# A change to a kernel

A Trainium2 kernel in raw Bass. Each change is traced through the code before it is run; then its result is given, and at the end why.

## The inputs

From the reference program:

~~~python
D_MODEL = 2048
BATCH = 1
SEQ = 128
DEPTH = 1
DEC_BATCH = 1
DEC_SEQ = 256
PAST_LEN = 128
GRID_W = 64
HEAD_DIM = 128
D_MIX = D_MODEL
D_ATTN = D_MIX // 2
D_CONV = D_MIX - D_ATTN
N_HEADS = D_ATTN // HEAD_DIM
N_KV_HEADS = 2
GQA_GROUP = N_HEADS // N_KV_HEADS
D_KV = N_KV_HEADS * HEAD_DIM
CONV_WIDTH = 3
N_EXPERTS = 16
EC_CAPACITY_FACTOR = 2
D_FF_EXPERT = D_MODEL // 2
Q_BLOCK = 128
ROPE_THETA = 10000.0
RMS_EPS = 1e-6
D_IN_PROJ = D_ATTN + 2 * D_KV + 3 * D_CONV
N_MOD = 6
kernel_name = "hybrid_attn_shortconv_ec_moe_dit_step"
_drawn_inputs = setup_inputs
def setup_inputs(seed: int = 0) -> dict:
    key = jax.random.key(seed)
    ks = jax.random.split(key, 24)
    f32 = jnp.float32
    nrm = lambda k, shape, s: jax.random.normal(k, shape, f32) * s
    d_in_s = D_MODEL ** -0.5
    return {
        "x_prompt": nrm(ks[0], (BATCH, SEQ, D_MODEL), 1.0),
        "x_sample": nrm(ks[1], (DEC_BATCH, DEC_SEQ, D_MODEL), 1.0),
        "cache_k": nrm(ks[2], (DEC_BATCH, DEPTH, PAST_LEN, N_KV_HEADS, HEAD_DIM), 1.0),
        "cache_v": nrm(ks[3], (DEC_BATCH, DEPTH, PAST_LEN, N_KV_HEADS, HEAD_DIM), 1.0),
        "c": nrm(ks[4], (DEC_BATCH, D_MODEL), 1.0),
        "c_ctx": nrm(ks[5], (D_MODEL,), 1.0),
        "w_ada": nrm(ks[6], (DEPTH, D_MODEL, N_MOD * D_MODEL), 0.5 * d_in_s),
        "b_ada": nrm(ks[7], (DEPTH, N_MOD * D_MODEL), 0.02),
        "g_norm1": 1.0 + nrm(ks[8], (DEPTH, D_MODEL), 0.02),
        "w_in": nrm(ks[9], (DEPTH, D_MODEL, D_IN_PROJ), d_in_s),
        "g_q": 1.0 + nrm(ks[10], (DEPTH, HEAD_DIM), 0.02),
        "g_k": 1.0 + nrm(ks[11], (DEPTH, HEAD_DIM), 0.02),
        "conv_w": nrm(ks[12], (DEPTH, CONV_WIDTH, D_CONV), CONV_WIDTH ** -0.5),
        "g_attn_out": 1.0 + nrm(ks[13], (DEPTH, D_ATTN), 0.02),
        "g_conv_out": 1.0 + nrm(ks[14], (DEPTH, D_CONV), 0.02),
        "w_out": nrm(ks[15], (DEPTH, D_MIX, D_MODEL), D_MIX ** -0.5),
        "g_norm2": 1.0 + nrm(ks[16], (DEPTH, D_MODEL), 0.02),
        "w_router": nrm(ks[17], (DEPTH, D_MODEL, N_EXPERTS), d_in_s),
        "w_gate": nrm(ks[18], (DEPTH, N_EXPERTS, D_MODEL, D_FF_EXPERT), d_in_s),
        "w_up": nrm(ks[19], (DEPTH, N_EXPERTS, D_MODEL, D_FF_EXPERT), d_in_s),
        "w_down": nrm(ks[20], (DEPTH, N_EXPERTS, D_FF_EXPERT, D_MODEL), D_FF_EXPERT ** -0.5),
    }
def setup_inputs(seed=0):
    import zlib
    import numpy as np
    out = dict(_drawn_inputs(seed))
    spreads = {}
    factors = {'g_norm1': 2.997, 'g_q': 8.0, 'g_attn_out': 8.0, 'g_conv_out': 8.0, 'g_norm2': 8.0}
    for name, (base, spread) in spreads.items():
        noise = np.random.default_rng([zlib.crc32(name.encode()), seed]).standard_normal(out[name].shape)
        drawn = base * np.exp(spread * noise) if base else spread * noise
        out[name] = __import__('jax').numpy.asarray(drawn.astype(out[name].dtype))
    for name, factor in factors.items():
        out[name] = (out[name] * factor).astype(out[name].dtype)
    return out
~~~

## The kernel

This version passes the check below. Parts that the changes do not touch are left out, as marked.

~~~python
from contextlib import ExitStack
import numpy as np
import concourse.bass as bass
from concourse import mybir
F32 = mybir.dt.float32
F32R = mybir.dt.float32r
ALU = mybir.AluOpType
ACT = mybir.ActivationFunctionType
AX_X = mybir.AxisListType.X
P = 128
D = 2048
KC = D // P
T_CTX, T_LAT = 128, 256
T = T_CTX + T_LAT
NT = T // P
HD = 128
NH, NKV = 8, 2
GROUP = NH // NKV
D_ATTN = NH * HD
D_CONV = D - D_ATTN
AC = D_ATTN // P
CCH = D_CONV // P
D_KV = NKV * HD
N_MOD = 6
NE = 16
FF = D // 2
FC = FF // P
CAP_CTX, CAP_LAT = 2 * T_CTX // NE, 2 * T_LAT // NE
CAP = CAP_CTX + CAP_LAT
PAIRS = NE // 2
ES = 64
# ... lines 32 to 35 left out
SCALE = HD ** -0.5
SLOT = 4096
BLK = 512
UC = 256
UNIT = 8 * UC
RAW = 3
# ... lines 42 to 54 stand in the diff
PER_PAIR = 2 * len(MATS)
RING = 8
WIDE = RING // 2
# ... lines 58 to 65 stand in the diff
    with ExitStack() as ctx:
        def sb(name, shape):
            return ctx.enter_context(nc.sbuf_tensor(name, shape, F32))
        def sem(name):
            return ctx.enter_context(nc.semaphore(name))
# ... lines 71 to 73 left out
        ring = sb("ring", [P, RING, SLOT])
        res = sb("res", [P, KC * T])
        hid_at = here()
        hid = sb("hid", [P, KC * T])
# ... lines 78 to 94 left out
        xT = res[:, :].rearrange("p (k t) -> p k t", k=KC)
        hT = hid[:, :].rearrange("p (k t) -> p k t", k=KC)
        mixT = mix[:, :].rearrange("p (k t) -> p k t", k=KC)
        x_rows = mix[:, :].rearrange("p (n d) -> p n d", n=NT)
        h2_rows = x_rows
# ... lines 100 to 130 left out
        ssum = [late[:, 2 * T:3 * T], late[:, 3 * T:4 * T]]
# ... lines 132 to 146 stand in the diff
        ones = early[:, 32 * KC + KC * NE:32 * KC + KC * NE + P]
        rope = early[:, 32 * KC + KC * NE + P:]
# ... lines 149 to 151 left out
        wr_gain3 = [w.rearrange("p (k e) -> p k e", k=KC) for w in wr_gain]
        shift_prod = mod_rows[0][:, 0:KC * NE]
        shift_sum = mod_rows[0][:, KC * NE:KC * NE + NT * NE].rearrange("p (t e) -> p t e", t=NT)
        vecT = sb("vecT", [P, V_ALL])
        biasT = sb("biasT", [P, N_MOD * KC])
# ... lines 157 to 164 stand in the diff
            assert moe_at[0] <= KC * T
            return hid[:, moe_at[0] - n:moe_at[0]]
# ... lines 167 to 174 stand in the diff
        x_in = [sem(f"x_in{n}") for n in range(NT)]
# ... lines 176 to 178 left out
        hi_ready, lo_ready, unit_used = sem("hi_ready"), sem("lo_ready"), sem("unit_used")
        h_hi, h_parts_ready = sem("h_hi"), sem("h_parts_ready")
        normed, mix_hi, mix_pool = sem("normed"), sem("mix_hi"), sem("mix_pool")
        ada_landed = [sem("ada_landed0"), sem("ada_landed1")]
# ... lines 183 to 193 stand in the diff
        conv_acc, conv_out = sem("conv_acc"), sem("conv_out")
# ... lines 195 to 198 left out
        csq_ready, csq_added = sem("csq_ready"), sem("csq_added")
# ... lines 200 to 211 stand in the diff
        last_turned, last_out = sem("last_turned"), sem("last_out")
# ... lines 213 to 223 left out
        U_QKV = 2 * o_b // UC
        U_CONV = 2 * 3 * D_CONV // UC
        U_OUT = 2 * D // UC
        U_ALL = U_QKV + U_CONV + U_OUT
        OUT_UNITS = [(0, 0), (1, 0), (0, 1), (1, 1)] + [(b, half) for b in range(2, U_OUT // 2) for half in range(2)]
# ... lines 229 to 234 left out
            def link(self, ins):
                self.n += 1
                ins.then_inc(self.s, 1)
                self.eng.wait_ge(self.s, self.n)
        block = ctx.enter_context(nc.Block())
        @block.sync
        def _(sp):
# ... lines 242 to 251 left out
            def unit_load(u, src, half, col, more=0):
                if u >= RAW:
                    sp.wait_ge(lo_ready, more + (u - RAW + 1))
                elif u == RAW - 1:
                    sp.wait_ge(w_used, N_ADA1 - 2)
                elif u == 0:
# ... lines 258 to 268 stand in the diff
                what, e = MATS[q // 2]
                part, slot = q % 2, WIDE_AT[q % WIDE]
                if what == "d":
                    src = down_rows[bass.ds(pair * 2 * FF + e * FF + part * BLK, BLK), :].rearrange("(p j) n -> p j n", j=4)
                else:
                    src = (gate_rows if what == "g" else up_rows)[bass.ds(pair * 2 * D + e * D + part * 1024, 1024), :]\
                        .rearrange("(p k) n -> p k n", k=8)
                rows = src.shape[1]
                dst = ring[:, slot:slot + 2, :].rearrange("p s n -> p (s n)").rearrange("p (k n) -> p k n", k=rows)
                lo, hi = (0, rows) if sub is None else (sub * rows // 2, (sub + 1) * rows // 2)
                sp.dma_start(dst[:, lo:hi, :], src[:, lo:hi, :]).then_inc(moe_landed[q % WIDE], 16)
            def last_down_load(q, sub):
                e, part, slot = MATS[q // 2][1], q % 2 * 2 + sub, WIDE_AT[q % WIDE] + sub
                for half in range(2):
                    first = (PAIRS - 1) * 2 * FF + e * FF + half * BLK
                    src = down_rows[first:first + BLK, part * BLK:(part + 1) * BLK].rearrange("(p j) n -> p j n", j=4)
                    dst = ring[:, slot, half * 4 * BLK:(half + 1) * 4 * BLK].rearrange("p (j n) -> p j n", j=4)
                    sp.dma_start(dst, src).then_inc(last_landed[part], 16)
            sp.wait_ge(unit_used, U_QKV + U_CONV)
            for slot in FIRST_LOADS:
                if slot == 7:
# ... lines 290 to 304 stand in the diff
            for j, used in ((0, 1), (1, 2)):
                sp.wait_ge(moe_used, LAST + used)
                expert_load(PAIRS - 1, j + WIDE)
            for j, used in ((2, 3), (3, 4)):
                sp.wait_ge(moe_used, LAST + used)
# ... lines 310 to 325 left out
        def _(pool):
# ... lines 327 to 329 left out
            def ada_load(m, k, j):
                pool.wait_ge(ada_free, k + (KC * (m - 2) + 1))
                pool.dma_start(ada_buf[j], ada_rows[bass.ds(k * P, P), m * D:(m + 1) * D]).then_inc(ada_landed[j], 16)
            for m in range(2, N_MOD):
                with pool.Fori(0, KC // 2 if m < N_MOD - 1 else KC // 2 - 1) as i:
                    for j in range(2):
                        ada_load(m, 2 * i + j, j)
# ... lines 337 to 354 stand in the diff
                return nc.tensor.matmul(out, lhsT, rhs, start=start, stop=stop, skip_group_check=True)
            pe.wait_ge(small_in, 16 * 11)
            nc.tensor.transpose(bank[1][:, 0:V_ALL], vec_rows, ident[0:V_ALL, 0:V_ALL])
            nc.tensor.transpose(bank[2][:, 0:N_MOD * KC], bias_rows, ident[0:N_MOD * KC, 0:N_MOD * KC]).then_inc(vec_turned, 1)
            def turn_groups(groups, src, banks, done, free):
                for g in groups:
                    free(g)
                    for j in range(4):
                        last = nc.tensor.transpose(banks[g % len(banks)][:, j * P:(j + 1) * P], src(g, j), ident[:, :])
                    last.then_inc(done, 1)
# ... lines 365 to 392 left out
            def event(n):
                m, k = 2 + n // (KC + 1), n % (KC + 1)
                if k < KC:
                    t = KC * (m - 2) + k
                    if k == 0 and m > 2:
                        pe.wait_ge(mod_read, m)
                    pe.wait_ge(ada_landed[t % 2], 16 * (t // 2 + 1))
                    ada(bank[0], k, ada_buf[t % 2], k == 0).then_inc(ada_free, 1)
                else:
                    pe.wait_ge(mod_rows_out, m + 1)
                    turn_mod(bank[0], mod_rows[0])
# ... lines 404 to 477 left out
            def half_chunk(u, j, half, values, ready=None, out=None):
                out = out or 1 + j
                for kk in range(8):
                    k = 8 * half + kk
                    if ready:
                        ready(k)
                    for wp, hh in THREE:
                        last = mm(bank[out][:, 0:T], weights_tile(u, kk, j, wp), values(hh, k),
                                  k == 0 and wp + hh == 0, k == KC - 1 and wp == 1)
                return last
# ... lines 488 to 521 left out
            for n in range(4):
# ... lines 523 to 525 left out
                for j in range(2):
# ... lines 527 to 529 left out
                    if j == 1:
                        last.then_inc(unit_used, 1)
                    elif half:
                        last.then_inc(out_acc, 1)
# ... lines 534 to 597 stand in the diff
                    k = 4 * q + kk
# ... lines 599 to 634 left out
            def turn_act(i, e):
                pe.wait_ge(act_ready, 2 * i + (e + 1))
                for j in range(4):
                    last = nc.tensor.transpose(bank[4][:, j * P:(j + 1) * P], act[:, j * P:(j + 1) * P], ident[:, :])
# ... lines 639 to 646 stand in the diff
                    part, slot = q % 2, WIDE_AT[q % WIDE]
# ... lines 648 to 655 stand in the diff
                        pe.wait_ge(act_ready, 2 * i + e)
# ... lines 657 to 663 stand in the diff
                            pe.wait_ge(y_out, 2 * i + e)
                        turn_act(i, e)
                    if last_pair and what == "d":
                        for sub in range(2):
# ... lines 668 to 670 left out
                            down_block(slot + sub, e, block, out).then_inc(moe_used, 1)
                            if e == 1:
                                if block:
# ... lines 674 to 680 stand in the diff
                        for sub in range(2):
                            if first and q < 2:
                                for quarter in ([0, 1], [2], [3], [])[2 * q + sub]:
                                    gather_quarter(quarter)
# ... lines 685 to 692 stand in the diff
                            pe.wait_ge(y_out, 2 * i)
                        else:
                            pe.wait_ge(mod_read, N_MOD)
# ... lines 696 to 727 left out
        def _(act_e):
            a = act_e
            def copy(out, in_):
# ... lines 731 to 737 stand in the diff
            a.dma_start(vec_rows[V_TAP:V_ALL, :], conv_w[0].rearrange("w (k p) -> (w k) p", p=P)).then_inc(small_in, 16)
            a.dma_start(bias_rows, b_ada[0].rearrange("(k p) -> k p", p=P)).then_inc(small_in, 16)
# ... lines 740 to 768 left out
            for k in range(1, KC, 2):
# ... lines 770 to 776 left out
                copy(hp[:, 0, k, :], xhatT[:, k, :]).then_inc(h_hi, 1)
# ... lines 778 to 780 left out
# ... lines 781 to 786 stand in the diff
# ... lines 787 to 869 left out
            def sq2_chunk(c):
# ... lines 871 to 873 left out
                nc.scalar.activation(sq2[c % 2], xT[:, c, :], ACT.Square).then_inc(sq2_ready, 1)
            for s in range(1, U_OUT + 1):
                if 1 < s < U_OUT - 1:
# ... lines 877 to 907 stand in the diff
# ... lines 908 to 916 left out
            def round_of(i, first=False, last_pair=False):
                silu(i, 0, first)
                for e in range(2):
                    a.wait_ge(give_turned, 2 * i + (e + 1))
                    copy(giveT[e], bank[2 + e][:, 0:T]).then_inc(giveT_ready, 1)
# ... lines 922 to 934 stand in the diff
            round_of(PAIRS - 1, last_pair=True)
            for q in range(4):
                a.wait_ge(moe_used, LAST + 13 + q)
# ... lines 938 to 945 left out
        def _(v):
# ... lines 947 to 957 left out
            for k in range(KC):
                v.wait_ge(sq_ready, k + 1)
                if k == 0:
                    copy(ssum1, sq1[0]).then_inc(sq_added, 1)
                else:
# ... lines 963 to 973 stand in the diff
            for k in range(KC):
                last = tt(xhatT[:, k, :], xT[:, k, :], ssum1, ALU.mult)
# ... lines 976 to 1041 left out
            def after_events(lo, hi):
                for n in range(lo, min(hi, EVENTS_FRONT)):
# ... lines 1044 to 1049 stand in the diff
            for u in range(U_QKV):
# ... lines 1051 to 1163 left out
            def sq2_add(c):
                v.wait_ge(sq2_ready, c + 1)
                if c:
                    v.wait_ge(sq2_added, c)
                tt(ssum2, ssum2, sq2[c % 2], ALU.add).then_inc(sq2_added, 1)
# ... lines 1169 to 1174 stand in the diff
                    ch.link(tt(shift_prod.rearrange("p (k e) -> p k e", k=KC), wr,
                               mod3[:, 3 * KC:4 * KC, n:n + 1].to_broadcast([P, KC, NE]), ALU.mult))
                    ch.link(nc.vector.tensor_reduce(shift_sum[:, n, :], shift_prod.rearrange("p (k e) -> p e k", k=KC), AX_X, ALU.add))
                copy(shift_sum[:, 2, :], shift_sum[:, 1, :]).then_inc(router_ready, 1)
            for s in range(1, U_OUT + 1):
# ... lines 1180 to 1187 left out
                for c in DRAINED[s - 1]:
                    if c < KC - 2:
# ... lines 1190 to 1243 stand in the diff
                tt(give[:, :, 0:2 * ES].rearrange("p t (e s) -> p t e s", e=2), by_tile,
# ... lines 1245 to 1254 stand in the diff
                               ALU.mult, ALU.add)
                last.then_inc(added, 1)
            def round_of(i, first=False, last_pair=False):
                for e in range(2):
# ... lines 1259 to 1262 left out
                    if e == 0:
                        if not first:
                            for k in range(KC):
                                v.wait_ge(sent, 16 * i + (k - 15))
                                add(k, 4 + k % 4)
                        if not last_pair:
# ... lines 1269 to 1283 stand in the diff
                round_of(i)
# ... lines 1285 to 1289 left out
def constants():
    out = np.zeros((P, C_ALL), np.float32)
    out[:, C_ID:C_ID + P] = np.eye(P, dtype=np.float32)
    half = HD // 2
# ... lines 1294 to 1297 left out
    for n in range(T_LAT // P):
        rows = ang[n * P:(n + 1) * P]
# ... lines 1300 to 1306 stand in the diff
_OUTS = [(1, T_CTX, D), (1, T_LAT, D), (1, 1, T_CTX, NKV, HD), (1, 1, T_CTX, NKV, HD)]
# ... lines 1308 to 1321 left out
~~~

## The check

Each version is built for the chip and then run in the instruction-level simulator with its race detector on. The run must end, and the outputs must be finite and agree with the reference within bounds. A version can fail by a data race, a semaphore race, a deadlock, NaN or inf, wrong values, a read of memory that it has not written, or a refusal by the build. The simulator fills memory that was never written with NaN and refuses most reads of bytes that still belong to an earlier tile.

## Change 1, to the kernel above

~~~diff
--- before.py
+++ after.py
@@ -42,13 +42,11 @@
 PARTS = 2
 BANK = 512
 COLS = [(0, T_CTX), (T_CTX, T)]
-EXP_AFTER = 5
-H2_POOL = [k for k in range(KC) if k % 3 == 2]
-H2_ACT = [k for k in range(KC) if k % 3 != 2]
 EVENTS = 4 * (KC + 1)
-EVENTS_FRONT = EVENTS - 5
+EVENTS_FRONT = EVENTS - 4
 C_ID, C_ROPE, C_IOTA = 0, P, P + 256
-C_ALL = C_IOTA + ES
+C_OFF = C_IOTA + ES
+C_ALL = C_OFF + 1
 V_C, V_CTX, V_G1, V_G2, V_GA, V_GC, V_TAP = 0, 16, 32, 48, 64, 72, 80
 V_ALL = V_TAP + 3 * CCH
 MATS = [("g", 0), ("u", 0), ("g", 1), ("d", 0), ("u", 1), ("d", 1)]
@@ -58,8 +56,9 @@
 LAST = PER_PAIR * (PAIRS - 1)
 FIRST_BANKS = [1, 2, 5, 6]
 LAST_BANKS = [2, 3, 0, 1]
-WIDE_AT = [4, 6, 2, 0]
-FIRST_LOADS = [4, 5, 6, 0, 2, 3, 7, 1]
+WIDE_AT = [4, 0, 2, 6]
+FIRST_LOADS = [4, 5, 6, 0, 1, 2, 3, 7]
+HALF_FIRST = WIDE
 def build(nc, x_prompt, x_sample, cache_k, cache_v, c, c_ctx, w_ada, b_ada, g_norm1, w_in, g_q, g_k, conv_w,
           g_attn_out, g_conv_out, w_out, g_norm2, w_router, w_gate, w_up, w_down, consts,
           y_prompt, y_sample, state_k, state_v):
@@ -132,15 +131,9 @@
         mod_rows = [late[:, 4 * T:4 * T + BANK], kv_flat[:, 0:BANK]]
         ada_buf = [ring[:, 7, 0:D], ring[:, 7, D:2 * D]]
         sq2, ssum2 = sq, ssum[0]
-        rt = ring[:, 1, :]
-        rstd2 = rt[:, 0:T]
-        affT, work, mask, rank = (rt[0:NE, n * T:(n + 1) * T] for n in (1, 2, 3, 4))
-        lg = rt[:, 5 * T:5 * T + NT * NE].rearrange("p (n e) -> p n e", n=NT)
-        r_small = rt[:, 5 * T + 64:5 * T + 64 + 16]
-        lg_parts = rt[:, 6 * T:7 * T]
-        top8 = rt[0:NE, 5 * T + 96:5 * T + 96 + 8]
         ident = sb("ident", [P, P])
-        iota = sb("iota", [P, ES])
+        iota_off = sb("iota", [P, ES + 1])
+        iota, rank_off = iota_off[:, 0:ES], iota_off[:, ES:ES + 1]
         early = sb("early", [P, 32 * KC + KC * NE + P + 256])
         cond = early[:, 0:32 * KC].rearrange("p (k n) -> p k n", k=KC)
         wr = early[:, 32 * KC:32 * KC + KC * NE].rearrange("p (k e) -> p k e", k=KC)
@@ -157,8 +150,8 @@
         mod3 = sb("mod", [P, N_MOD * KC, 2])
         gain = sb("gain", [P, 2, KC, 2])
         stat = sb("stat", [P, 32])
-        slotP = sb("slotP", [P, 6 * PAIRS])
-        affP = sb("affP", [P, 6 * PAIRS])
+        perm_raw = sb("perm_raw", [P, 4 * KC]).rearrange("p (m n k) -> p m n k", m=2, n=2)
+        perm_vec = sb("perm_vec", [P, 3 * KC]).rearrange("p (m k) -> p m k", m=3)
         moe_at = [0]
         def moe_piece(n):
             moe_at[0] += n
@@ -167,8 +160,20 @@
         xs = moe_piece(KC * PW).rearrange("p (k s) -> p k s", k=KC)
         act = moe_piece(BANK)
         actT = moe_piece(BANK)
+        rt_at = moe_at[0]
         y_sb = [moe_piece(2 * BANK), moe_piece(2 * BANK)]
         giveT = [moe_piece(T), moe_piece(T)]
+        slotP, affP = moe_piece(6 * PAIRS), moe_piece(6 * PAIRS)
+        rt = hid[:, rt_at:rt_at + 4 * BANK]
+        lg_parts = rt[:, 0:T]
+        RT = 64
+        aff2 = rt[:, T:T + 2 * RT].rearrange("p (h e) -> p h e", h=2)
+        work, mask, rank = (rt[0:RT, T + 2 * RT + n * T_LAT:T + 2 * RT + (n + 1) * T_LAT] for n in range(3))
+        small_at = T + 2 * RT + 3 * T_LAT
+        lg = rt[:, small_at:small_at + NT * NE].rearrange("p (n e) -> p n e", n=NT)
+        r_small = rt[:, small_at + 64:small_at + 80]
+        top8 = rt[0:RT, small_at + 96:small_at + 104]
+        rstd2 = stat[:, 20:20 + NT]
         psum = ctx.enter_context(nc.psum_tensor("psum", [P, 8, BANK], F32))
         bank = [psum[:, i, :] for i in range(8)]
         small_in, cache_in, wr_in = sem("small_in"), sem("cache_in"), sem("wr_in")
@@ -183,11 +188,11 @@
         ada_free = sem("ada_free")
         moe_landed = [sem(f"moe_landed{n}") for n in range(WIDE)]
         last_landed = [sem(f"last_landed{n}") for n in range(4)]
-        moe_used = sem("moe_used")
+        moe_used, half_used = sem("moe_used"), sem("half_used")
         vec_turned, vec_ready, cond_ready = sem("vec_turned"), sem("vec_ready"), sem("cond_ready")
         x_turned, x_out_dve, x_out_act = sem("x_turned"), sem("x_out_dve"), sem("x_out_act")
         sq_ready, sq_added, sums_done = sem("sq_ready"), sem("sq_added"), sem("sums_done")
-        var_ready, std_ready = sem("var_ready"), sem("std_ready")
+        var_ready, std_ready, inv_ready = sem("var_ready"), sem("std_ready"), sem("inv_ready")
         gains_ready, mod_rows_out, mod_turned, mod_read = sem("gains_ready"), sem("mod_rows_out"), sem("mod_turned"), sem("mod_read")
         h_dve, h_act = sem("h_dve"), sem("h_act")
         qkv_acc, qkv_out = sem("qkv_acc"), sem("qkv_out")
@@ -200,12 +205,12 @@
         mix_ready = sem("mix_ready")
         out_acc, x1_ready = sem("out_acc"), sem("x1_ready")
         sq2_ready, sq2_added = sem("sq2_ready"), sem("sq2_added")
-        h2n_ready, h2_act, h2n_pool, h2_pool = sem("h2n_ready"), sem("h2_act"), sem("h2n_pool"), sem("h2_pool")
+        vecs_in, perm_moved, perm_ready, padded = sem("vecs_in"), sem("perm_moved"), sem("perm_ready"), sem("padded")
         router_ready = sem("router_ready")
         logits_done, logits_out, logits_turned, shifted, exp2_done, aff_ready = sem("logits_done"), sem("logits_out"), sem("logits_turned"), sem("shifted"), sem("exp2_done"), sem("aff_ready")
         aff_turned, rank_ready, rank_turned, routed = sem("aff_turned"), sem("rank_ready"), sem("rank_turned"), sem("routed")
         rows_turned, rows_out = sem("rows_turned"), sem("rows_out")
-        pick_ready, gathered, xs_dve, xs_act = sem("pick_ready"), sem("gathered"), sem("xs_dve"), sem("xs_act")
+        pick_ready, gathered, xs_ready, xs_scaled = sem("pick_ready"), sem("gathered"), sem("xs_ready"), sem("xs_scaled")
         give_ready, give_turned, giveT_ready = sem("give_ready"), sem("give_turned"), sem("giveT_ready")
         sil_ready, act_ready, act_turned, actT_ready = sem("sil_ready"), sem("act_ready"), sem("act_turned"), sem("actT_ready")
         y_out, y_last, sent, added = sem("y_out"), sem("y_last"), sem("sent"), sem("added")
@@ -258,11 +263,23 @@
                     sp.wait_ge(w_used, N_ADA1 - 3)
                 sp.dma_start(raw_unit(u).rearrange("p (k n) -> p k n", n=UC), src[:, 8 * half:8 * half + 8, bass.ds(col, UC)])\
                     .then_inc(raw_landed[u % RAW], 16)
+            def perm_move(m):
+                sp.wait_ge(mod_rows_out, m + 1)
+                for j in range(4):
+                    for n in range(2):
+                        sp.dma_start(perm_raw[64 * (j % 2):64 * (j % 2) + 64, m - 3, n, 8 * (j // 2):8 * (j // 2) + 8],
+                                     mod_rows[0][32 * j + n:32 * j + n + 1, :]).then_inc(perm_moved, 16)
             for u in range(U_QKV):
                 unit_load(u, in_rows, u % 2, u // 2 * UC)
-            with sp.Fori(0, D_CONV // UC) as i:
+            def conv_loads(i):
                 for j in range(6):
                     unit_load(U_QKV + j, in_rows, j % 2, i * UC + (o_u, o_c, o_b)[j // 2], 6 * i)
+            with sp.Fori(0, 2) as i:
+                conv_loads(i)
+            perm_move(3)
+            with sp.Fori(2, D_CONV // UC) as i:
+                conv_loads(i)
+            perm_move(4)
             for j, (b, half) in enumerate(OUT_UNITS):
                 unit_load(U_QKV + U_CONV + j, out_rows, half, b * UC)
             def expert_load(pair, q, sub=None):
@@ -290,15 +307,22 @@
                     sp.wait_ge(ada_free, 2 + 64)
                 if slot == 0:
                     sp.wait_ge(lo_ready, U_ALL)
+                if slot == 1:
+                    sp.wait_ge(unit_used, U_ALL - 1)
                 if slot == 2:
                     sp.wait_ge(unit_used, U_ALL)
                 if slot == 3:
-                    sp.wait_ge(logits_done, 1)
-                if slot == 1:
-                    sp.wait_ge(routed, 1)
-                    sp.wait_ge(h2_pool, len(H2_POOL))
+                    sp.wait_ge(sums_done, 4)
                 expert_load(0, WIDE_AT.index(slot // 2 * 2), slot % 2)
-            with sp.Fori(0, PAIRS - 1) as i:
+            for j in range(HALF_FIRST):
+                sp.wait_ge(half_used, j + 1)
+                expert_load(0, j + WIDE, 0)
+                sp.wait_ge(moe_used, j + 1)
+                expert_load(0, j + WIDE, 1)
+            for j in range(HALF_FIRST, PER_PAIR):
+                sp.wait_ge(moe_used, j + 1)
+                expert_load((j + WIDE) // PER_PAIR, (j + WIDE) % PER_PAIR)
+            with sp.Fori(1, PAIRS - 1) as i:
                 for j in range(PER_PAIR):
                     sp.wait_ge(moe_used, PER_PAIR * i + (j + 1))
                     expert_load(i + (j + WIDE) // PER_PAIR, (j + WIDE) % PER_PAIR)
@@ -337,18 +361,10 @@
             for k in range(LO_EARLY):
                 pool.wait_ge(mix_hi, k + 1)
                 nc.gpsimd.tensor_tensor(ap[:, 1, k, :], mixT[:, k, :], ap[:, 0, k, :].bitcast(F32), ALU.subtract).then_inc(mix_pool, 1)
-            pool.wait_ge(gains_ready, 2)
-            pool.wait_ge(h2n_ready, 1)
-            for n, k in enumerate(H2_POOL):
-                nc.gpsimd.tensor_tensor(hT[:, k, :], xT[:, k, :], rstd2, ALU.mult).then_inc(h2n_pool, 1)
-                pool.wait_ge(h2n_pool, n + 1)
-                for c_n, (lo, hi) in enumerate(COLS):
-                    last = nc.gpsimd.tensor_scalar(hT[:, k, lo:hi], hT[:, k, lo:hi], gain[:, 1, k, c_n:c_n + 1],
-                                                   mod3[:, 3 * KC + k, c_n:c_n + 1], ALU.mult, ALU.add)
-                last.then_inc(h2_pool, 1)
-                if n == 0:
-                    for j in range(2):
-                        ada_load(N_MOD - 1, KC - 2 + j, j)
+            for j in range(2):
+                ada_load(N_MOD - 1, KC - 2 + j, j)
+            pool.wait_ge(unit_used, U_ALL - 1)
+            nc.gpsimd.memset(aff2, -1.0).then_inc(padded, 1)
         @block.tensor
         def _(pe):
             def mm(out, lhsT, rhs, start, stop):
@@ -534,64 +550,64 @@
                     if n == 0 and j == 0:
                         pe.wait_ge(csq_added, CCH)
                         mm(bank[4][:, 0:T], ones, ssum[1], True, True).then_inc(sums_done, 1)
-            def out_block(b, more):
-                for half in range(2):
-                    u = U_QKV + U_CONV + 2 * b + half
-                    pe.wait_ge(lo_ready, 2 * more + (u + 1))
-                    for j in range(2):
-                        if half == 0:
-                            pe.wait_ge(x1_ready, 2 * more + (2 * b + j - 1))
-                        last = half_chunk(u, j, half, mixed)
-                        if j == 1:
-                            last.then_inc(unit_used, 1)
-                        elif half:
-                            last.then_inc(out_acc, 1)
-            with pe.Fori(0, 3) as i:
-                out_block(2, 2 * i)
-                out_block(3, 2 * i)
+            def out_half(b, half):
+                u = U_QKV + U_CONV + 2 * b + half
+                pe.wait_ge(lo_ready, u + 1)
+                for j in range(2):
+                    if half == 0:
+                        pe.wait_ge(x1_ready, 2 * b + j - 1)
+                    last = half_chunk(u, j, half, mixed)
+                    if j == 1:
+                        last.then_inc(unit_used, 1)
+                    elif half:
+                        last.then_inc(out_acc, 1)
+            def router(chunks):
+                for k in chunks:
+                    j = 32 * (k % 4)
+                    pe.wait_ge(x1_ready, k + 1)
+                    for n, (lo, hi) in enumerate(COLS):
+                        last = mm(bank[5 + n][j:j + NE, lo:hi], wr_gain3[n][:, k, :], xT[:, k, lo:hi], k < 4, k >= KC - 4)
+                return last
+            for b in range(2, U_OUT // 2):
+                out_half(b, 0)
+                if b == 6:
+                    pe.wait_ge(router_ready, 1)
+                    mm(bank[4][:, 0:NT * NE], ones, shift_sum.rearrange("p t e -> p (t e)"), True, True)
+                    router(range(0, 10))
+                if b == 7:
+                    router(range(10, 13))
+                out_half(b, 1)
+            event(EVENTS_FRONT)
+            router(range(13, KC)).then_inc(logits_done, 1)
             pe.wait_ge(sq2_added, KC - 2)
-            mm(bank[3][:, 0:T], ones, ssum2, True, False)
-            pe.wait_ge(sq2_ready, KC - 1)
-            mm(bank[3][:, 0:T], ones, sq2[0], False, False)
             pe.wait_ge(sq2_ready, KC)
-            mm(bank[3][:, 0:T], ones, sq2[1], False, True).then_inc(sums_done, 1)
-            pe.wait_ge(router_ready, 1)
-            mm(bank[2][:, 0:NT * NE], ones, shift_sum.rearrange("p t e -> p (t e)"), True, True)
-            for k in range(KC):
-                j = 32 * (k % 4)
-                for n, (lo, hi) in enumerate(COLS):
-                    out = bank[4 if n else 2][j:j + NE, lo + P:hi + P]
-                    last = mm(out, wr_gain3[n][:, k, :], xT[:, k, lo:hi], k < 4, k >= KC - 4)
-            last.then_inc(logits_done, 1)
-            event(EVENTS_FRONT)
-            event(EVENTS_FRONT + 1)
+            for t in range(NT):
+                for n, squares in enumerate((ssum2, sq2[0], sq2[1])):
+                    last = mm(bank[4][:, 64 + t:65 + t], squares[:, t * P:(t + 1) * P], ones[:, 0:1], n == 0, n == 2)
+            last.then_inc(sums_done, 1)
+            rows_banks = [bank[7], bank[1], bank[2], bank[5]]
             def rows_free(g):
-                k = g // NT * 4 + 3
-                if g % NT == 0:
-                    pe.wait_ge(h2_act, sum(n <= k for n in H2_ACT))
-                    pe.wait_ge(h2_pool, sum(n <= k for n in H2_POOL))
                 if g >= 4:
                     pe.wait_ge(rows_out, g - 3)
             def rows_src(g, j):
-                return hT[:, g // NT * 4 + j, g % NT * P:(g % NT + 1) * P]
-            rows_banks = [bank[5], bank[6], bank[7], bank[1]]
+                return xT[:, g // NT * 4 + j, g % NT * P:(g % NT + 1) * P]
+            turn_groups(range(3), rows_src, rows_banks, rows_turned, rows_free)
             pe.wait_ge(logits_out, 1)
             for t in range(NT):
                 last = nc.tensor.transpose(bank[3][:, t * P:(t + 1) * P], lg_parts[:, t * P:(t + 1) * P], ident[:, :])
             last.then_inc(logits_turned, 1)
-            turn_groups(range(3), rows_src, rows_banks, rows_turned, rows_free)
+            turn_groups(range(3, 5), rows_src, rows_banks, rows_turned, rows_free)
+            event(EVENTS_FRONT + 1)
             pe.wait_ge(aff_ready, 1)
-            for t in range(NT):
-                last = nc.tensor.transpose(bank[3][0:NE, t * P:(t + 1) * P], lg[:, t, :], ident[:, :])
+            for h in range(2):
+                last = nc.tensor.transpose(bank[3][0:RT, h * P:(h + 1) * P], aff2[:, h, :], ident[:, :])
             last.then_inc(aff_turned, 1)
-            turn_groups(range(3, 6), rows_src, rows_banks, rows_turned, rows_free)
+            turn_groups(range(5, 9), rows_src, rows_banks, rows_turned, rows_free)
             event(EVENTS_FRONT + 2)
-            turn_groups(range(6, 9), rows_src, rows_banks, rows_turned, rows_free)
-            event(EVENTS_FRONT + 3)
             turn_groups(range(9, 12), rows_src, rows_banks, rows_turned, rows_free)
             pe.wait_ge(rank_ready, 1)
-            for t in range(NT):
-                last = nc.tensor.transpose(bank[4][:, t * NE:(t + 1) * NE], rank[:, t * P:(t + 1) * P], ident[0:NE, 0:NE])
+            for h in range(2):
+                last = nc.tensor.transpose(bank[4][:, P + h * RT:P + (h + 1) * RT], rank[:, h * P:(h + 1) * P], ident[0:RT, 0:RT])
             last.then_inc(rank_turned, 1)
             def gather_quarter(q):
                 for kk in range(4):
@@ -639,8 +655,8 @@
                 last.then_inc(act_turned, 1)
                 pe.wait_ge(giveT_ready, 2 * i + 2)
                 pe.wait_ge(actT_ready, 2 * i + (e + 1))
-            def landed(i, q):
-                pe.wait_ge(moe_landed[q % WIDE], 48 * i + 16 * (q // WIDE + 2))
+            def landed(i, q, first):
+                pe.wait_ge(moe_landed[q % WIDE], 48 * i + (32 if first and q < WIDE else 16 * (q // WIDE + 3)))
             def round_of(i, first=False, last_pair=False):
                 for q in range(PER_PAIR):
                     what, e = MATS[q // 2]
@@ -648,8 +664,7 @@
                     start = first and e == 0
                     if part == 0 and what == "g":
                         if e == 0 and not first:
-                            pe.wait_ge(xs_dve, 2 * i + 2)
-                            pe.wait_ge(xs_act, 2 * i + 2)
+                            pe.wait_ge(xs_ready, 4 * i + 4)
                         if not start:
                             pe.wait_ge(sil_ready, 2 * i + e)
                     if part == 0 and what == "u" and not start:
@@ -657,7 +672,7 @@
                     if part == 0 and what == "d":
                         if e == 1 and not last_pair:
                             gather(i + 1)
-                            pe.wait_ge(xs_act, 2 * i + 3)
+                            pe.wait_ge(xs_ready, 4 * i + 5)
                         if not first:
                             pe.wait_ge(added, 16 * i)
                         if not start:
@@ -674,7 +689,7 @@
                                     turn_result(block - 1)
                                 send_last(block)
                         continue
-                    landed(i, q)
+                    landed(i, q, first)
                     if what == "d":
                         last = down(slot, e, part)
                     else:
@@ -685,8 +700,10 @@
                                 if q == 0 and sub == 0:
                                     pe.wait_ge(mod_rows_out, N_MOD)
                                     turn_mod(bank[2], act)
-                                pe.wait_ge(xs_dve if sub else xs_act, q + 1)
+                                pe.wait_ge(xs_ready, 2 * q + sub + 1)
                             last = up_or_gate(slot, what, e, part, sub)
+                            if first and q < HALF_FIRST and sub == 0:
+                                last.then_inc(half_used, 1)
                     last.then_inc(moe_used, 1)
                     if q == 3:
                         if not first:
@@ -731,7 +748,7 @@
                 return nc.scalar.activation(out, in_, ACT.Copy)
             a.dma_start(ident[:, :], consts[:, C_ID:C_ID + P]).then_inc(small_in, 16)
             a.dma_start(rope, consts[:, C_ROPE:C_ROPE + 256]).then_inc(small_in, 16)
-            a.dma_start(iota[:, :], consts[:, C_IOTA:C_IOTA + ES]).then_inc(small_in, 16)
+            a.dma_start(iota_off[:, :], consts[:, C_IOTA:C_IOTA + ES + 1]).then_inc(small_in, 16)
             for src, row, n in ((c, V_C, 16), (c_ctx.rearrange("(a d) -> a d", a=1), V_CTX, 16), (g_norm1, V_G1, 16),
                                 (g_norm2, V_G2, 16), (g_attn_out, V_GA, AC), (g_conv_out, V_GC, CCH)):
                 a.dma_start(vec_rows[row:row + n, :], src[0].rearrange("(k p) -> k p", p=P)).then_inc(small_in, 16)
@@ -781,6 +798,10 @@
             a.dma_start(vc, cache_v[0, 0].rearrange("s h d -> s (h d)")).then_inc(cache_in, 16)
             a.dma_start(gqk[:, 0:HD], g_q[0].partition_broadcast(P)).then_inc(cache_in, 16)
             a.dma_start(gqk[:, HD:2 * HD], g_k[0].partition_broadcast(P)).then_inc(cache_in, 16)
+            a.dma_start(perm_vec[:, 0:2, :].rearrange("p m (a b) -> p m a b", a=2),
+                        b_ada[0, 3 * D:5 * D].rearrange("(m a p b) -> p m a b", m=2, a=2, p=P)).then_inc(vecs_in, 16)
+            a.dma_start(perm_vec[:, 2, :].rearrange("p (a b) -> p a b", a=2),
+                        g_norm2[0].rearrange("(a p b) -> p a b", a=2, p=P)).then_inc(vecs_in, 16)
             a.dma_start(wr, w_router[0].rearrange("(k p) e -> p k e", p=P)).then_inc(wr_in, 16)
             for u in range(U_QKV):
                 if u:
@@ -877,31 +898,22 @@
                     hi_part(U_QKV + U_CONV + s + 1)
                 for chunk in DRAINED[s]:
                     sq2_chunk(chunk)
+            a.wait_ge(logits_done, 1)
+            copy(lg_parts[:, 0:T_CTX], bank[5][:, 0:T_CTX]).then_inc(logits_out, 1)
             root(rstd2)
-            a.wait_ge(gains_ready, 2)
-            rows_banks = [bank[5], bank[6], bank[7], bank[1]]
+            rows_banks = [bank[7], bank[1], bank[2], bank[5]]
             def rows_copy_out(groups):
                 for g in groups:
                     a.wait_ge(rows_turned, g + 1)
                     part, half = g // NT // 2, g // NT % 2
-                    copy(h2_rows[:, g % NT, part * 1024:(part + 1) * 1024].rearrange("p (a b) -> p a b", a=8)[:, :, 64 * half:64 * half + 64],
-                         rows_banks[g % 4][:, :].rearrange("p (b a) -> p a b", a=8)).then_inc(rows_out, 1)
-            for m, k in enumerate(H2_ACT):
-                a.wait_ge(h2n_ready, m + 1)
-                for n, (lo, hi) in enumerate(COLS):
-                    last = nc.scalar.activation(hT[:, k, lo:hi], hT[:, k, lo:hi], ACT.Identity,
-                                                scale=gain[:, 1, k, n:n + 1], bias=mod3[:, 3 * KC + k, n:n + 1])
-                last.then_inc(h2_act, 1)
-                if m == EXP_AFTER:
-                    a.wait_ge(shifted, 1)
-                    nc.scalar.activation(lg, lg, ACT.Exp).then_inc(exp2_done, 1)
-                if m == 7:
-                    rows_copy_out(range(3))
-            rows_copy_out(range(3, 12))
-            def xs_copy(i):
-                for q in (0, 2):
-                    a.wait_ge(gathered, 4 * i + (q + 1))
-                    copy(xs[:, 4 * q:4 * q + 4, :], bank[4 + q][:, :].rearrange("p (k s) -> p k s", k=4)).then_inc(xs_act, 1)
+                    nc.scalar.activation(h2_rows[:, g % NT, part * 1024:(part + 1) * 1024].rearrange("p (a b) -> p a b", a=8)[:, :, 64 * half:64 * half + 64],
+                                         rows_banks[g % 4][:, :].rearrange("p (b a) -> p a b", a=8), ACT.Copy,
+                                         scale=rstd2[:, g % NT:g % NT + 1]).then_inc(rows_out, 1)
+            a.wait_ge(inv_ready, 1)
+            rows_copy_out(range(1))
+            a.wait_ge(shifted, 1)
+            nc.scalar.activation(lg, lg, ACT.Exp).then_inc(exp2_done, 1)
+            rows_copy_out(range(1, 12))
             def silu(i, e, first):
                 a.wait_ge(moe_used, PER_PAIR * i + (2 + 4 * e))
                 if not (first and e == 0):
@@ -922,13 +934,11 @@
                 silu(i, 1, first)
                 rows_copy(i, 0, last_pair)
                 if not last_pair:
-                    xs_copy(i + 1)
                     rows_copy(i, 1)
             def result_out(q):
                 for t in range(NT):
                     a.wait_ge(last_turned, NT * q + t + 1)
                     copy(y_rows[:, t, q * BLK:(q + 1) * BLK], bank[4 + t][:, :]).then_inc(last_out, 1)
-            xs_copy(0)
             round_of(0, first=True)
             with a.Fori(1, PAIRS - 1) as i:
                 round_of(i)
@@ -963,11 +973,15 @@
                     v.wait_ge(sq_added, k)
                     tt(ssum1, ssum1, sq1[k % 2], ALU.add).then_inc(sq_added, 1)
             roots = [0]
-            def invert_root(out, sums, n):
+            def invert_root(out, sums, n, done=None):
                 roots[0] += 1
                 ts(out, sums, 1.0 / n, EPS, ALU.mult, ALU.add).then_inc(var_ready, 1)
                 v.wait_ge(std_ready, roots[0])
-                ch.link(nc.vector.reciprocal(out, out))
+                if done is None:
+                    ch.link(nc.vector.reciprocal(out, out))
+                else:
+                    nc.vector.reciprocal(out, out).then_inc(done, 1)
+                    v.wait_ge(done, 1)
             v.wait_ge(sums_done, 1)
             invert_root(ssum1, bank[3][:, 0:T], D)
             v.wait_ge(x_out_act, 6)
@@ -1044,6 +1058,8 @@
                     m, k = 2 + n // (KC + 1), n % (KC + 1)
                     if k == KC - 1:
                         v.wait_ge(ada_free, 2 + KC * (m - 1))
+                        if m == 4:
+                            v.wait_ge(perm_moved, 16 * 8)
                         copy(mod_rows[0], bank[0][:, :]).then_inc(mod_rows_out, 1)
                     if k == KC:
                         mod_out(m)
@@ -1169,6 +1185,13 @@
             def router():
                 gains(1, 4, V_G2)
                 v.wait_ge(wr_in, 16)
+                v.wait_ge(perm_moved, 16 * 16)
+                v.wait_ge(vecs_in, 32)
+                for m in range(2):
+                    last = tt(perm_raw[:, m, :, :], perm_raw[:, m, :, :], perm_vec[:, m, :].unsqueeze(1).to_broadcast([P, 2, KC]), ALU.add)
+                ch.link(last)
+                stt(perm_raw[:, 1, :, :], perm_raw[:, 1, :, :], 1.0, perm_vec[:, 2, :].unsqueeze(1).to_broadcast([P, 2, KC]),
+                    ALU.add, ALU.mult).then_inc(perm_ready, 1)
                 for n in range(2):
                     tt(wr_gain3[n], wr, gain[:, 1, :, n:n + 1].to_broadcast([P, KC, NE]), ALU.mult)
                 for n in range(2):
@@ -1190,54 +1213,47 @@
                         sq2_add(c)
                 if s == 6:
                     router()
+            v.wait_ge(logits_done, 1)
+            copy(lg_parts[:, T_CTX:T], bank[6][:, T_CTX:T]).then_inc(logits_out, 1)
             v.wait_ge(sums_done, 4)
-            v.wait_ge(unit_used, U_ALL)
-            invert_root(rstd2, bank[3][:, 0:T], D)
-            v.wait_ge(x1_ready, KC)
-            def h2_norm(chunks):
-                for k in chunks:
-                    tt(hT[:, k, :], xT[:, k, :], rstd2, ALU.mult).then_inc(h2n_ready, 1)
-            h2_norm(H2_ACT[:6])
-            v.wait_ge(logits_done, 1)
-            for n, (lo, hi) in enumerate(COLS):
-                last = tt(lg_parts[:, lo:hi], bank[4 if n else 2][:, lo + P:hi + P], rstd2[:, lo:hi], ALU.mult)
-            last.then_inc(logits_out, 1)
-            h2_norm(H2_ACT[6:8])
+            invert_root(rstd2, bank[4][:, 64:64 + NT], D, inv_ready)
             v.wait_ge(logits_turned, 1)
             parts = bank[3][:, 0:T].rearrange("p (t j e) -> p t e j", t=NT, j=4)
+            by_token = [P, NT, NE]
             ch.link(nc.vector.tensor_reduce(lg, parts[:, :, 0:NE, :], AX_X, ALU.add))
-            ch.link(tt(lg, lg, bank[2][:, 0:NT * NE].rearrange("p (t e) -> p t e", t=NT), ALU.add))
+            ch.link(tt(lg, lg, rstd2.unsqueeze(2).to_broadcast(by_token), ALU.mult))
+            ch.link(tt(lg, lg, bank[4][:, 0:NT * NE].rearrange("p (t e) -> p t e", t=NT), ALU.add))
             ch.link(nc.vector.tensor_reduce(r_small[:, 0:3], lg, AX_X, ALU.max))
-            tt(lg, lg, r_small[:, 0:3].unsqueeze(2).to_broadcast([P, NT, NE]), ALU.subtract).then_inc(shifted, 1)
-            h2_norm(H2_ACT[8:])
+            tt(lg, lg, r_small[:, 0:3].unsqueeze(2).to_broadcast(by_token), ALU.subtract).then_inc(shifted, 1)
             v.wait_ge(exp2_done, 1)
             ch.link(nc.vector.tensor_reduce(r_small[:, 3:6], lg, AX_X, ALU.add))
             ch.link(nc.vector.reciprocal(r_small[:, 6:9], r_small[:, 3:6]))
-            tt(lg, lg, r_small[:, 6:9].unsqueeze(2).to_broadcast([P, NT, NE]), ALU.mult).then_inc(aff_ready, 1)
+            v.wait_ge(padded, 1)
+            tt(aff2[:, 0:2, 0:NE], lg[:, 1:NT, :], r_small[:, 7:9].unsqueeze(2).to_broadcast([P, 2, NE]), ALU.mult)
+            tt(aff2[:, 0, 2 * NE:3 * NE], lg[:, 0, :], r_small[:, 6:7].to_broadcast([P, NE]), ALU.mult).then_inc(aff_ready, 1)
             v.wait_ge(aff_ready, 1)
             def by_pair(ap):
                 return ap[:, 0:6 * PAIRS].rearrange("p (i t e) -> p t i e", t=NT, e=2)
-            ch.link(copy(by_pair(affP), lg.rearrange("p t (i e) -> p t i e", e=2)))
+            def from_tiles(out, tiles):
+                copy(by_pair(out)[:, 1:NT], tiles[:, :, 0:NE].rearrange("p t (i e) -> p t i e", e=2))
+                return copy(by_pair(out)[:, 0], tiles[:, 0, 2 * NE:3 * NE].rearrange("p (i e) -> p i e", e=2))
+            ch.link(from_tiles(affP, aff2))
             v.wait_ge(aff_turned, 1)
-            copy(affT, bank[3][0:NE, 0:T])
-            ch.link(copy(work, bank[3][0:NE, 0:T]))
-            for cap, (lo, hi) in ((CAP_CTX, COLS[0]), (CAP_LAT, COLS[1])):
+            ch.link(copy(work, bank[3][0:RT, 0:T_LAT]))
+            for cap, rows in ((CAP_CTX, RT), (CAP_LAT - CAP_CTX, NE)):
                 for _ in range(cap // 8):
-                    ch.link(nc.vector.max(top8, work[:, lo:hi]))
-                    ch.link(nc.vector.match_replace(work[:, lo:hi], top8, work[:, lo:hi], -1.0))
+                    ch.link(nc.vector.max(top8[0:rows], work[0:rows]))
+                    ch.link(nc.vector.match_replace(work[0:rows], top8[0:rows], work[0:rows], -1.0))
             ch.link(ts(mask, work, 0.0, None, ALU.is_lt))
-            for first, (lo, hi) in ((0.0, COLS[0]), (float(CAP_CTX), COLS[1])):
-                last = nc.vector.tensor_tensor_scan(rank[:, lo:hi], mask[:, lo:hi], affT[:, lo:hi], first, ALU.add, ALU.bypass)
-            ch.link(last)
-            ch.link(tt(rank, rank, mask, ALU.mult))
-            ts(rank, rank, -1.0, None, ALU.add).then_inc(rank_ready, 1)
+            ch.link(nc.vector.tensor_tensor_scan(rank, mask, mask, 0.0, ALU.add, ALU.bypass))
+            stt(rank, rank, rank_off[0:RT], mask, ALU.add, ALU.mult).then_inc(rank_ready, 1)
             v.wait_ge(rank_turned, 1)
-            copy(by_pair(slotP), bank[4][:, 0:NT * NE].rearrange("p (t i e) -> p t i e", t=NT, e=2)).then_inc(routed, 1)
+            from_tiles(slotP, bank[4][:, P:P + 2 * RT].rearrange("p (h e) -> p h e", h=2)).then_inc(routed, 1)
             def make(i):
                 six = [P, 6, ES]
                 pick3 = pick.rearrange("p (a s) -> p a s", a=6)
                 tt(pick3, slotP[:, bass.ds(6 * i, 6)].unsqueeze(2).to_broadcast(six),
-                   iota[:, :].unsqueeze(1).to_broadcast(six), ALU.is_equal).then_inc(pick_ready, 1)
+                   iota.unsqueeze(1).to_broadcast(six), ALU.is_equal).then_inc(pick_ready, 1)
                 v.wait_ge(pick_ready, i + 1)
                 aff = affP[:, bass.ds(6 * i, 6)].rearrange("p (t e) -> p t e", e=2)
                 by_tile = pick.rearrange("p (t e s) -> p t e s", t=NT, e=2)
@@ -1245,10 +1261,20 @@
                    aff.unsqueeze(3).to_broadcast([P, NT, 2, ES]), ALU.mult)
                 last = tt(give[:, :, 2 * ES:], by_tile[:, :, 0, :], aff[:, :, 0:1].to_broadcast([P, NT, ES]), ALU.mult)
                 last.then_inc(give_ready, 1)
-            def xs_copy(i):
-                for q in (1, 3):
+            def xs_out(i, quarters):
+                v.wait_ge(perm_ready, 1)
+                for q in quarters:
                     v.wait_ge(gathered, 4 * i + (q + 1))
-                    copy(xs[:, 4 * q:4 * q + 4, :], bank[4 + q][:, :].rearrange("p (k s) -> p k s", k=4)).then_inc(xs_dve, 1)
+                    src = bank[4 + q][:, :].rearrange("p (k e s) -> p k e s", k=4, e=2)
+                    dst = xs[:, 4 * q:4 * q + 4, :].rearrange("p k (e s) -> p k e s", e=2)
+                    for n, (lo, hi) in enumerate(((0, CAP_CTX), (CAP_CTX, ES))):
+                        scale = perm_raw[:, 1, n, 4 * q:4 * q + 4].unsqueeze(2).unsqueeze(3).to_broadcast([P, 4, 2, hi - lo])
+                        tt(dst[:, :, :, lo:hi], src[:, :, :, lo:hi], scale, ALU.mult).then_inc(xs_scaled, 1)
+                    for n, (lo, hi) in enumerate(((0, CAP_CTX), (CAP_CTX, ES))):
+                        shift = perm_raw[:, 0, n, 4 * q:4 * q + 4].unsqueeze(2).unsqueeze(3).to_broadcast([P, 4, 2, hi - lo])
+                        v.wait_ge(xs_scaled, 8 * i + (2 * q + n + 1))
+                        last = tt(dst[:, :, :, lo:hi], dst[:, :, :, lo:hi], shift, ALU.add)
+                    last.then_inc(xs_ready, 1)
             def add(k, b):
                 for n, (lo, hi) in enumerate(COLS):
                     last = stt(xT[:, k, lo:hi], bank[b][:, lo:hi], mod3[:, 5 * KC + k, n:n + 1], xT[:, k, lo:hi],
@@ -1269,15 +1295,17 @@
                             v.wait_ge(give_turned, 2 * i + 2)
                             make(i + 1)
                     elif not last_pair:
-                        xs_copy(i + 1)
+                        xs_out(i + 1, range(3))
                     v.wait_ge(act_turned, 2 * i + (e + 1))
                     copy(actT, bank[4][:, :]).then_inc(actT_ready, 1)
+                    if e and not last_pair:
+                        xs_out(i + 1, range(3, 4))
             v.wait_ge(routed, 1)
             v.wait_ge(rows_out, 12)
             v.wait_ge(ada_free, 2 + 64)
             make(0)
             copy(act, bank[0][:, :]).then_inc(mod_rows_out, 1)
-            xs_copy(0)
+            xs_out(0, range(4))
             mod_out(N_MOD - 1)
             round_of(0, first=True)
             with v.Fori(1, PAIRS - 1) as i:
@@ -1300,7 +1328,8 @@
         o = C_ROPE + n * P
         out[:, o:o + 64] = np.cos(rows)
         out[:, o + 64:o + 128] = np.sin(rows)
-    out[:, C_IOTA:] = np.arange(ES, dtype=np.float32)
+    out[:, C_IOTA:C_OFF] = 1 + np.arange(ES, dtype=np.float32)
+    out[0:NE, C_OFF] = CAP_CTX
     return out
 _INS = ["x_prompt", "x_sample", "cache_k", "cache_v", "c", "c_ctx", "w_ada", "b_ada", "g_norm1", "w_in", "g_q", "g_k",
         "conv_w", "g_attn_out", "g_conv_out", "w_out", "g_norm2", "w_router", "w_gate", "w_up", "w_down"]
~~~

### Trace

1. Hunks in order.
- Constants: EVENTS_FRONT 63→64, C_OFF column added, WIDE_AT and FIRST_LOADS reordered, HALF_FIRST = 4.
- `rt` leaves ring slot 1. `iota` grows by one column. `perm_raw` (64 floats) and `perm_vec` (48) are new. `slotP`/`affP` become pieces of `hid`. `rt` becomes `hid[:, rt_at:rt_at + 2048]`, over `y_sb`. `rstd2` moves into `stat`.
- Semaphores: `half_used`, `inv_ready`, `vecs_in`, `perm_moved`, `perm_ready`, `padded`, `xs_ready`, `xs_scaled` are added. The h2 ones and `xs_dve`/`xs_act` are removed.
- SP: `perm_move(3)` between conv loads and `perm_move(4)` after them, new gates for slots 1 and 3, half-chunk reloads.
- Pool: the h2 work goes, and a memset of `aff2` comes.
- PE: the out loop is unrolled, with router matmuls in banks 5 and 6, sums in bank 4, row transposes from `xT`, and a 64-row routing transpose.
- ACT: row copies take `scale=rstd2`, and the exp is moved.
- DVE: permuted gains, packed top-k, and `xs_out` with scale and shift.
- The constants table is filled to match.

2. SBUF space. Named growth is iota +1, perm +112, `slotP`/`affP` −96, so 17 floats, 68 bytes. Ring 32768 and three 6144-float buffers (`res`, `hid`, `mix`, if `mix` is its own `sb`) give 51200 floats. The small ones are 128+65+1152+104+96+192+64+32+64+48 = 1945. The sum is 53145 floats = 212580 bytes, against about 208 KiB. It fits if no unseen piece and little padding is added.

3. Does `perm_move(3)` read rows that are later overwritten? It waits `mod_rows_out` 4. Eight DMAs add 128. DVE waits `perm_moved` 16*8 before the m = 4 copy, and the second eight cannot start before `mod_rows_out` 5. The count of 128 therefore has one source. `shift_prod` is rewritten only after `perm_moved` 256. The permutation sends column 512j+8p+b to partition 64(j%2)+p, column 8(j//2)+b, which is the "(a p b)" order of `perm_vec`. Closed for order. The placement of events among QKV and conv units is left out.

4. Pool's last ada loads. t = 62 needs `ada_free` 63, that is 2+61, met once t = 60 (event 63, a front event) is consumed. t = 63 needs event 64, which PE issues after `out_half(7, 1)`. Events 65 and 66 follow on PE. No cycle there. This order matters for the memset: Pool reaches it only after its wait for `ada_free` 64.

5. That value needs care. `ada_load(N_MOD - 1, KC - 1, 1)` waits `ada_free >= 15 + (16*3 + 1) = 64`. The base is 2, as shown by the closing wait `ada_free, 2 + 64`. Value 64 therefore means 62 tiles t = 0..61 consumed, and t = 61 is n = 64 (m = 5, k = 13: 2 + 64//17 = 5, 64 % 17 = 13). PE issues `event(EVENTS_FRONT)` after the whole loop over b, so after `out_half(7, 1)`.

6. Where does `aff2` lie? The first `moe_piece` is `xs`, KC*PW; the bank view `"p (k s) -> p k s", k=4` over 512 makes PW 128, so `xs` is 0..2048. `act` and `actT` end at 3072 = `rt_at`. `aff2` is `hid` 3456..3584, the first 128 columns of chunk 9. The last out unit reads mixed chunks 8..15, and the parts of `mixT` may lie in `hid`. The memset's own gate, `unit_used, U_ALL - 1`, would let unit 51 still run.

7. Step 5 closes that gap. The increment on `event(64)` comes from a matmul behind every matmul of unit 51, and the Trainium skill's page "TensorE: Matmul & The Clock Gate" says matmuls start and complete in program order. Pool waits for it on its own queue before the memset. So `unit_used, U_ALL - 1` is redundant and `hid` is free of readers of the mixed parts.

8. Other writes into `rt`. `lg_parts` is written after `logits_done` 1, whose matmuls follow unit 51. ACT copies bank 5 columns 0..128, DVE bank 6 columns 128..384; `logits_out` reaches 1 from either copy. PE then runs:
```
pe.wait_ge(logits_out, 1)
for t in range(NT):
    last = nc.tensor.transpose(bank[3][:, t * P:(t + 1) * P], lg_parts[:, t * P:(t + 1) * P], ident[:, :])
```
Tile t = 0 reads ACT's part and tiles 1 and 2 read DVE's 128..384. Before the change a single DVE increment covered both. Now there are two increments, on two engines, and the wait asks for one.

9. Does another wait cover the missing copy? Between the copies and this wait PE runs `turn_groups(range(3), ...)`; `rows_free` waits only for g ≥ 4. The preceding waits (`sq2_added`, `sq2_ready`) concern squares. DVE's copy stands after `sq2_add` work and a wait on `logits_done`; ACT's copy has the same gate. Nothing PE waits on follows either copy. If ACT's small [128,128] copy ends first, PE may transpose columns 128..384 that DVE is still writing. If DVE's ends first, columns 0..128 are open. Both are SBUF read against write with no order. The same wait can also be met by either of two unordered increments.

10. Bank hazards. `rows_banks` = 7, 1, 2, 5. Groups 0..2 take 7, 1, 2; group 3 takes bank 5 after the `logits_out` wait. ACT reads bank 5 for `lg_parts`. With the wait at 1 met by DVE alone, that read is not ordered either. This repeats the fault.

11. Routing. Rows 0..15 and 16..31 hold lat and pad of half 0, rows 32..47 hold ctx. Pads are −1. Two rounds of 8 run on 64 rows (CAP_CTX 16) and two more on 16 rows (32 in all). But `aff2` half 1 holds the second 128 latent tokens in rows 0..15, so a row spans 256 latent tokens; half 0 alone holds context. `mask` of pad entries is 1, but ctx real entries come first in the scan, so their rank is right. Pad rows are not copied by `from_tiles`. `rank_off` is 16 for the latent rows, and iota starts at 1. Unselected gives 0. Consistent.

12. `xs_out`. `xs_scaled` rises 8 per pair, with waits 8i+2q+n+1; `xs_ready` rises 4 per pair, and PE waits 4i+4 and 4i+5. In `round_of(i)`, `gather(i + 1)` then `xs_ready` 4i+5 matches quarter 0 of pair i+1. Counts agree. SP's half reloads follow `half_used` and `moe_used`, and the landed count of 32 for q < 4 covers both first halves. It holds provided no second-round load can fill in: the next load waits for use of that slot's halves, so sub 0 is consumed, yet its reload's 16 could stand in only for values above 32. Closed.

13. Ranking. The `logits_out` wait of 1 against two increments on different engines is certain in the code. A semaphore count met by either increment is a threshold shortfall, and its visible effect is the unordered `lg_parts` access, unless a wait count in the left-out lines differs, which none does since this wait is printed. No earlier fault was found. The forecast is a data race on `lg_parts`, with a semaphore race as the close alternative name for the same line.

Verdict before the run: it fails with a data race (chance of passing: 12 in 100).

### Result

The version failed with a semaphore race.

~~~text
SemaphoreRace: PE (I-4453) waits for semaphore $183 logits_out >= 1, which can be met by DVE (I-7319) (incremented it to 1) and also by Activation (I-6240) (incremented it to 2): on hardware the wait may pass after either.
~~~

## Trying a fix

Step 8 found this fault. PE (I-4453) waits for `logits_out` >= 1, semaphore $183. DVE (I-7319), the bank 6 copy, raises it to 1; Activation (I-6240), the bank 5 copy, raises it to 2. The transposes need both, so the count must be 2.

~~~diff
--- before.py
+++ after.py
@@ -593,5 +593,5 @@
                 return xT[:, g // NT * 4 + j, g % NT * P:(g % NT + 1) * P]
             turn_groups(range(3), rows_src, rows_banks, rows_turned, rows_free)
-            pe.wait_ge(logits_out, 1)
+            pe.wait_ge(logits_out, 2)
             for t in range(NT):
                 last = nc.tensor.transpose(bank[3][:, t * P:(t + 1) * P], lg_parts[:, t * P:(t + 1) * P], ident[:, :])
~~~

Only the two printed copies raise `logits_out`, once each, so 2 needs both in either order. It also orders ACT's read of bank 5 before group 3 overwrites it. No cycle arises: both copies wait only for `logits_done` 1, which PE raises earlier. The edit takes no space. The remaining risk is a hidden second fault, in the `hid` pieces, the `perm_move` placement or left-out readers, since the run stopped at this wait. Chance of passing: 77 in 100.

The patched version passed the check.

The pass confirms the count: at 2 the wait needs one increment from each copy. The printed code alone does not show that no left-out line raises `logits_out`; the message, which names two increments, and the pass agree with it. That cures the fault and adds no order beyond what the transposes and group 3 need. It gives up nothing of the change; PE merely waits for whichever copy ends later. The printed code shows no other place to mend. The pass does not prove each other hunk alone, and the patched version was not run on a chip.

## Why change 1 failed

An increment that a wait for at least a count did not count is safe when it is ordered after the wait, or after the increments counted; this is settled from the tools' source. Here it was ordered after neither. Before the change one DVE increment, `last.then_inc(logits_out, 1)`, followed both writes of `lg_parts`, so a count of 1 was enough.

A chip could be harmed. The Trainium skill's page "Trainium Architecture — The Big Picture" says that the engines run in parallel and synchronize only through semaphores, so PE could transpose columns still being written and give wrong router logits. The skill's page "PSUM — Partial Sum Buffer" makes group 3's write to bank 5 beside ACT's read a collision error, if the two overlap in time. Neither was run on a chip.

The trace in hindsight. Steps 8 and 9 hold and reach the cause; step 9 even wrote that the wait "can also be met by either of two unordered increments". Step 13 then put the memory effect first and forecast a data race, with the semaphore race as "the close alternative name". It assumed that the unordered access would be the one reported. The semaphore race holds whichever copy ends first, and step 13 itself called the wait "certain in the code", which pointed to it.

Step 10's hazard on bank 5 rests on the same wait, and the count of 2 in the patched version closes it. Step 2's sum recounts to 1945 small floats, 53145 in all and 212580 bytes, which fits under the assumptions that it states.

To carry over. When a copy with one semaphore increment is split over two engines, recount every wait on that semaphore; a threshold that either increment alone can meet is a semaphore race in itself, unless an earlier wait already covers one of the increments, or the increment not counted is ordered after the wait or after the increment counted, and, as here, it can be reported before the data race it permits.
